# A change to a kernel

A Trainium2 kernel in raw Bass. Each change is traced through the code before it is run; then its result is given, and at the end why.

## The inputs

From the reference program:

~~~python
D_MODEL = 2048
BATCH = 1
SEQ = 256
DEPTH = 2
DEC_BATCH = 8
DEC_SEQ = 1
PAST_LEN = 2048
PAGE_SIZE = 128
N_EVEN = (DEPTH + 1) // 2
N_ODD = DEPTH // 2
MIX_W = D_MODEL
GLA_HEADS = 4
GLA_W = MIX_W // 2
GLA_DV = GLA_W // GLA_HEADS
GLA_KEY_W = GLA_W // 2
GLA_DK = GLA_KEY_W // GLA_HEADS
GLA_GATE_RANK = 16
GLA_GATE_TEMP = 16.0
POOL_W = MIX_W - GLA_W
POOL_WINDOWS = (2, 4, 8, 16)
POOL_GROUPS = len(POOL_WINDOWS)
POOL_GC = POOL_W // POOL_GROUPS
POOL_PAST = max(POOL_WINDOWS) - 1
EVEN_IN = 2 * GLA_KEY_W + 2 * GLA_W + GLA_GATE_RANK + POOL_W
HGRN_W = MIX_W // 2
HGRN_DK = 128
HGRN_HEADS = HGRN_W // HGRN_DK
HGRN_DV = HGRN_W // HGRN_HEADS
CONF_W = MIX_W - HGRN_W
CONV_W = 31
CONV_PAST = CONV_W - 1
ODD_IN = 4 * HGRN_W + 2 * CONF_W
D_FF = 4 * D_MODEL
LA_CHUNK = 64
EPS = 1e-6
MIN_GATE = 1e-30
kernel_name = 'hybrid_gla_pool_hgrn2_conformer_decode_step'
~~~

The reference program's inputs, by name, type and shape:

~~~text
x_prompt: float32 [1, 256, 2048]
x_sample: float32 [8, 1, 2048]
c_prompt: float32 [1, 2048]
c_sample: float32 [8, 2048]
state_gla: float32 [1, 8, 4, 128, 256]
state_pool: float32 [1, 8, 15, 1024]
state_hgrn: float32 [1, 8, 8, 128, 128]
state_conv: float32 [1, 8, 30, 1024]
w_ada: float32 [2, 2048, 12288]
b_ada: float32 [2, 12288]
norm_mix: float32 [2, 2048]
norm_mlp: float32 [2, 2048]
norm_final: float32 [2048]
ev_w_in: float32 [1, 2048, 4112]
ev_w_gate_up: float32 [1, 16, 512]
ev_b_gate: float32 [1, 512]
ev_gla_norm: float32 [1, 256]
ev_pool_w: float32 [1, 4, 256, 256]
ev_pool_scale: float32 [1, 1024]
ev_w_out: float32 [1, 2048, 2048]
od_w_in: float32 [1, 2048, 6144]
od_lb_raw: float32 [1, 1024]
od_hgrn_norm: float32 [1, 128]
od_conv_w: float32 [1, 31, 1024]
od_conv_b: float32 [1, 1024]
od_ln_g: float32 [1, 1024]
od_ln_b: float32 [1, 1024]
od_w_out: float32 [1, 2048, 2048]
mlp_w_up: float32 [2, 2048, 8192]
mlp_w_down: float32 [2, 8192, 2048]
~~~

## The kernel

This version passes the check below. Parts that the changes do not touch are left out, as marked.

~~~python
from contextlib import ExitStack
import numpy as np
import concourse.bass as bass
from concourse import mybir
F32 = mybir.dt.float32
F32R = mybir.dt.float32r
I32 = mybir.dt.int32
U8 = mybir.dt.uint8
ALU = mybir.AluOpType
ACT = mybir.ActivationFunctionType
AX = mybir.AxisListType
P = 128
D = 2048
KT = D // P
TP = 256
NS = 8
T = TP + NS
NC = NS + 1
GC = 256
MT = GC // P
UK = 4
NU = KT // UK
UW = UK * GC
CH = 128
NCH = TP // CH
LEVELS = 7
HG = 4
DK = 128
WINDOWS = (2, 4, 8, 16)
POOL_PAST = 15
TAPS = 31
CONV_PAST = 30
EPS = 1e-6
MIN_GATE = 1e-30
TWO60 = float(2 ** 60)
FF_CHUNKS = 4
POOL_TAIL = POOL_PAST + NS
CONV_TAIL = CONV_PAST + NS
VA = {"norm_mix": 0, "norm_mlp": 32, "norm_final": 64}
VB = {"ev_b_gate": 0, "ev_gla_norm": 4, "ev_pool_scale": 6, "od_lb_raw": 14, "od_hgrn_norm": 22,
      "od_conv_b": 23, "od_ln_g": 31, "od_ln_b": 39}
VB_ROWS = 47
SH1, SC1, G1, SH2, SC2, G2 = range(0, 96, 16)
def make_plan():
# ... lines 45 to 51 left out
    for name, kind, count in order:
        plan[name] = (kind, count, g, a)
        g += count
        a += {"ada": count, "gemm": 0, "mixed": 2}[kind]
    return plan
PLAN = make_plan()
FILLS = {"ada0b": {"gate": 1, "past": 2, "vt0": 1, **{f"kv0_{b}": 1 + b % 2 for b in range(NS)},
# ... lines 59 to 64 left out
def fills(count, point):
    for name, points in FILLS.items():
        for _ in range(points.get(point, 0)):
            yield name, (count.next() - 1) % 32
def constants():
    s, t = np.arange(CH)[:, None], np.arange(CH)[None, :]
    masks = np.zeros((CH, LEVELS, CH), np.int32)
    for lv in range(LEVELS):
        h = 1 << lv
        masks[:, lv, :] = (s // (2 * h) == t // (2 * h)) & (s % (2 * h) < h) & (t % (2 * h) >= h)
    inv = np.zeros((P, len(WINDOWS), 16), np.float32)
    for g, w in enumerate(WINDOWS):
        inv[:, g, :] = 1.0 / np.minimum(np.arange(16) + 1, w).astype(np.float32)
    return {"ident": np.eye(P, dtype=np.float32), "masks": masks.reshape(CH, LEVELS * CH),
            "inv_count": inv.reshape(P, -1)}
START_BANKS = 2 + KT
CONSTS = len(VA) + len(VB) + 1
SMALL_OUTS = 9
CHUNK_GROUPS = (20, 16)
OPAIRS = [0, 4, 6, 8]
class Count:
    def __init__(self):
        self.n = 0
    def next(self):
        self.n += 1
        return self.n
def build(nc, io, out):
    stack = ExitStack()
    with stack:
        used = [(nc.sbuf_base + 31) // 32 * 32]
        def at(name, shape, dt, offset):
            return nc.alloc_sbuf_tensor_at(name, shape, dt, offset=offset)
        def sb(name, shape, dt=F32):
            size = int(np.prod(shape[1:])) * (1 if dt == U8 else 4)
            offset = used[0]
            used[0] += (size + 31) // 32 * 32
            assert used[0] <= nc.sbuf_top, (name, used[0], nc.sbuf_top)
            return at(name, shape, dt, offset)
        def arena(size):
            offset = used[0]
            used[0] += (size + 31) // 32 * 32
            assert used[0] <= nc.sbuf_top
            return offset
        def sem(name):
            return stack.enter_context(nc.semaphore(name))
        x = sb("x", [P, KT, T])
        raw = sb("raw", [P, 2, NU, UW])
        w_hi = sb("w_hi", [P, NU, UW], F32R)
        w_lo = sb("w_lo", [P, NU, UW], F32R)
        mod = sb("mod", [P, 2, 96, NC])
        amod = sb("amod", [P, KT, NC])
        CW = 2 * NC
# ... lines 117 to 191 left out
        AW = KT * 16 + P - 16
# ... lines 193 to 196 left out
        ps = stack.enter_context(nc.psum_tensor("ps", [P, 4, 512], F32))
        pm = stack.enter_context(nc.psum_tensor("pm", [P, 4, 512], F32))
# ... lines 199 to 201 left out
        split_used = sem("split_used")
        evacuated = sem("evacuated")
        turned = sem("turned")
        mod_ready = sem("mod_ready")
# ... lines 206 to 306 left out
        HEADS = [dict(layer=0, nv=8, dv=256, q=0, k=4, v=8, bufs=2),
                 dict(layer=1, nv=4, dv=128, q=0, k=8, v=16, bufs=4),
                 dict(layer=1, nv=4, dv=128, q=4, k=12, v=20, bufs=4)]
        SETS = 1 + LEVELS
        BANKS_Z = 2 * KT
        def halves(t, w):
            v = t.rearrange("p h (n s w) -> p h n s w", s=2, w=w)
            return v[:, :, :, 0, :], v[:, :, :, 1, :]
        def kv_bank(q, b, o):
            dv = HEADS[q]["dv"]
            return pm[:, o // 512 if dv == 256 else b % 2, o % 512:o % 512 + dv]
        def state(q, b):
            n = HG * HEADS[q]["dv"]
            at_ = (b % HEADS[q]["bufs"]) * n
            return st[:, at_ // 1024, at_ % 1024:at_ % 1024 + n]
        def transfers(q, b):
            i = b % HEADS[q]["bufs"]
            before = sum(len(range(i, NS, HEADS[r]["bufs"])) for r in range(q) if i < HEADS[r]["bufs"])
            return before + b // HEADS[q]["bufs"] + 1
        def bank2(p):
            return ps[:, MT * p:MT * p + MT, 0:T]
        block = stack.enter_context(nc.Block())
        @block.sync
        def _(sp):
            def group(g, p, view, col, k0):
                for h in range(2):
                    if not isinstance(g, int) or g >= 2:
                        sp.wait_ge(lo_ready, NU * (g - 2) + (2 * h + 2))
                    sp.dma_start(raw[:, p, 2 * h:2 * h + 2, :].rearrange("p u (k n) -> p (u k) n", n=GC),
                                 view[:, bass.ds(k0 + 8 * h, 8), bass.ds(col, GC)]).then_inc(raw_in[p][h], 16)
            def phase(count, g, view, col, k0=0, between=None):
                peel = 1 if count == 2 or (isinstance(g, int) and g == 0) else 0
                for i in range(2 * peel):
                    group(g + i, i, view, col(i), k0)
                if between:
                    between()
                if count // 2 > peel:
                    with sp.Fori(0, count // 2 - peel) as j:
                        for p in range(2):
                            i = 2 * j + (2 * peel + p)
                            group(g + i, p, view, col(i), k0)
            def kview(w):
                return w.rearrange("(k p) n -> p k n", p=P)
            def static_phase(name, view, col, k0=0):
                phase(PLAN[name][1], PLAN[name][2], view, col, k0)
# ... lines 352 to 354 left out
            def x_in():
                sp.dma_start(x_rows[:, :, :], io["x_prompt"][0].rearrange("(c p) d -> p c d", p=P)).then_inc(rows_in, 16)
                sp.dma_start(xs_rows[:, :], io["x_sample"].rearrange("b t d -> (b t) d")).then_inc(rows_in, 16)
            ada = [kview(io["w_ada"][l]) for l in range(2)]
            up = [kview(io["mlp_w_up"][l]) for l in range(2)]
            down = [kview(io["mlp_w_down"][l]) for l in range(2)]
            phase(PLAN["ada0a"][1], 0, ada[0], lambda i: i * GC, between=x_in)
            g0 = PLAN["in0"][2]
            w = kview(io["ev_w_in"][0])
            phase(12, g0, w, lambda i: i * GC)
            phase(4, g0 + 12, w, lambda i: (12 + i) * GC + 16)
            static_phase("ada0b", ada[0], lambda i: (16 + i) * GC)
            static_phase("out0", kview(io["ev_w_out"][0]), lambda i: i * GC)
            def mlp_layer(l):
                g0 = PLAN["up0_0" if l == 0 else "up1_0"][2]
                with sp.Fori(0, FF_CHUNKS) as f:
                    g = g0 + CHUNK_GROUPS[l] * f
                    for b in range(2):
                        view, k0 = (up[l], 0) if b == 0 else (down[l], f * KT)
                        col = (lambda i: f * D + i * GC) if b == 0 else (lambda i: i * GC)
                        if l == 0:
                            for i in range(2):
                                group(g + 2 * i, 0, view, col(i), k0)
                                group(g + (2 * i + 1), 1, ada[1], (4 * f + (2 * b + i)) * GC, 0)
                            phase(6, g + 4, view, lambda i: col(i + 2), k0)
                            g = g + 10
                        else:
# ... lines 382 to 384 left out
            w = kview(io["od_w_in"][0])
            static_phase("glu", w, lambda i: (16 + i) * GC)
            static_phase("in1", w, lambda i: i * GC)
            static_phase("ada1b", ada[1], lambda i: (16 + i) * GC)
            static_phase("out1", kview(io["od_w_out"][0]), lambda i: i * GC)
            mlp_layer(1)
            for r in range(3):
# ... lines 392 to 401 left out
        def _(pool):
            steps = Count()
            def step(ins):
                ins.then_inc(pool_step, 1)
                pool.wait_ge(pool_step, steps.next())
# ... lines 407 to 421 left out
            def scales(r):
                pool.wait_ge(amod_ready, r + 1)
                pool.wait_ge(rstd_ready, r + 1)
                pool.wait_ge(x_ready, (0, 8, 40, 48)[r] + 1) if r else pool.wait_ge(tr_taken, START_BANKS)
                for k in range(1, KT, 2):
                    if k >= 5:
                        pool.wait_ge(h_ready, KT * r + k - 3)
                    step(nc.gpsimd.tensor_tensor(hs[:, k % 4, :], x[:, k, 0:TP], rstd[:, 0:TP], ALU.mult))
                    nc.gpsimd.tensor_tensor(hs[:, k % 4, :], hs[:, k % 4, :], amod[:, k, 0:1].broadcast_to([P, TP]),
                                            ALU.mult).then_inc(hs_odd, 1)
# ... lines 432 to 439 left out
                def load(b):
                    pool.dma_start(state(q, b).rearrange("p (h v) -> p h v", h=HG),
                                   src[b, hsl].rearrange("h k v -> k h v")).then_inc(st_in[b % nb], 16)
# ... lines 443 to 453 left out
            def prompt_state(q):
                h = HEADS[q]
                name, hsl = ("new_gla_prompt", slice(0, HG)) if h["layer"] == 0 else ("new_hgrn_prompt", slice(h["q"], h["q"] + HG))
                pool.wait_ge(s2_ready, q + 1)
                pool.dma_start(out[name][0, 0, hsl].rearrange("h k v -> k h v"),
                               s2[:, 0:HG * h["dv"]].rearrange("p (h v) -> p h v", h=HG)).then_inc(small_out, 16)
# ... lines 460 to 464 left out
            pool.wait_ge(masks_in, 32)
            pool.wait_ge(evacuated, PLAN["in0"][2] + 16)
            pool.wait_ge(alr_psum, 1)
            pool.dma_start(pastu[:, :], io["state_pool"][0].rearrange("b r c -> (b r) c")).then_inc(past_in, 16)
            states_first = None
            u = z[:, 24:32, 0:TP]
            for g, w in enumerate(WINDOWS):
# ... lines 472 to 480 left out
                nc.gpsimd.tensor_tensor(d[:, :, 0:16], src[:, :, 0:16], inv, ALU.mult)
                step(nc.gpsimd.tensor_scalar(d[:, :, 16:TP], src[:, :, 16:TP], 1.0 / w, None, ALU.mult))
                nc.gpsimd.tensor_tensor(d, d, u[:, 2 * g:2 * g + 2, :], ALU.subtract).then_inc(pool_d, 1)
            states(0)
            pool.wait_ge(tail_ready, 1)
            pool.dma_start(out["new_pool_prompt"][0, 0], tail[0:POOL_PAST, :]).then_inc(small_out, 16)
            pool.dma_start(out["new_pool_sample"][0, :, POOL_PAST - 1, :], tail[POOL_PAST:POOL_TAIL, :]).then_inc(small_out, 16)
            prompt_state(0)
            scales(1)
            pool.wait_ge(pool_psum, 4)
            pool.dma_start(cw_rows[:, :], io["od_conv_w"][0]).then_inc(aw_in, 16)
            scales(2)
            pool.wait_ge(split_used, NU * (PLAN["in1"][2] + 16))
            pool.dma_start(pastc[:, :, :], io["state_conv"][0].rearrange("(a b) r c -> (b r) a c", b=4)).then_inc(past_in, 16)
            pool.wait_ge(tail_ready, 2)
            pool.dma_start(out["new_conv_prompt"][0, 0], tail[0:CONV_PAST, :]).then_inc(small_out, 16)
            pool.dma_start(out["new_conv_sample"][0, :, CONV_PAST - 1, :], tail[CONV_PAST:CONV_TAIL, :]).then_inc(small_out, 16)
            for q in (1, 2):
                states(q)
                prompt_state(q)
            scales(3)
        @block.tensor
        def _(pe):
            def products(g, p, xh, xl, ready):
                pe.wait_ge(evacuated, g - 1)
                for u in range(NU):
                    ready(u)
                    pe.wait_ge(lo_ready, NU * g + (u + 1))
                    for m in range(MT):
                        acc = ps[:, MT * p + m, 0:T]
                        for kk in range(UK):
                            k = UK * u + kk
                            cols = slice(kk * GC + m * P, kk * GC + (m + 1) * P)
                            nc.tensor.matmul(acc, w_hi[:, u, cols], xh[:, k, :], start=(k == 0), stop=False)
                            nc.tensor.matmul(acc, w_hi[:, u, cols], xl[:, k, :], start=False, stop=False)
                            last = nc.tensor.matmul(acc, w_lo[:, u, cols], xh[:, k, :], start=False, stop=(k == KT - 1))
                    last.then_inc(split_used, 1)
            def clear_sums():
                nc.tensor.matmul(pm[:, 0, 0:T], ones[:, :], zero[:, :].broadcast_to([P, T]), start=True, stop=False,
                                 skip_group_check=True)
            def sums(norm, i, parity):
                pe.wait_ge(sq_ready, norm + i + 1)
                for m in range(MT):
                    last = nc.tensor.matmul(pm[:, 0, 0:T], ones[:, :], sq[:, parity, m, :], start=False,
                                            stop=False, skip_group_check=True)
                last.then_inc(ss_done, 1)
            def gemm(count, g, xh, xl, ready, norm=None):
                if norm is None:
                    with pe.Fori(0, count // 2) as j:
                        for p in range(2):
                            products(g + 2 * j + p, p, xh, xl, ready)
                    return
                for p in range(2):
                    products(g + p, p, xh, xl, ready)
                clear_sums()
                sums(norm, 0, 0)
                with pe.Fori(0, count // 2 - 1) as j:
                    for p in range(2):
                        i = 2 * j + (2 + p)
                        products(g + i, p, xh, xl, ready)
                        sums(norm, i - 1, 1 - p)
                sums(norm, count - 1, 1)
            def mixed(a, g, xh, xl, ready, norm=None):
                def ready_after_ada(u):
                    if u == 0:
                        pe.wait_ge(mod_ready, a + 2)
                    ready(u)
                products(g, 0, xh, xl, ready)
                ada_group(a, g + 1, 1, turn_last=False)
                products(g + 2, 0, xh, xl, ready)
                if norm:
                    clear_sums()
                    sums(norm, 0, 0)
                pe.wait_ge(evacuated, g + 2)
                ada_turn(a, 1)
                ada_group(a + 1, g + 3, 1, turn_last=False)
                products(g + 4, 0, xh, xl, ready)
                if norm:
                    sums(norm, 1, 1)
                pe.wait_ge(evacuated, g + 4)
                ada_turn(a + 1, 1)
                products(g + 5, 1, xh, xl, ready_after_ada)
                if norm:
                    sums(norm, 2, 0)
                with pe.Fori(0, 2) as j:
                    for p in range(2):
                        i = 2 * j + (4 + p)
                        products(g + 2 + i, p, xh, xl, ready)
                        if norm:
                            sums(norm, i - 1, 1 - p)
                if norm:
                    sums(norm, 7, 1)
            def ada_turn(a, p):
                pe.wait_ge(mod_ready, a - 1) if not isinstance(a, int) or a >= 2 else None
                for m in range(MT):
                    last = nc.tensor.matmul(ps[:, MT * p + 1, m * NC:(m + 1) * NC], mod_rows[:, p, m * P:(m + 1) * P],
                                            sel[:, :], start=True, stop=True)
                last.then_inc(turned, 1)
            def ada_group(a, g, p, turn_last=True):
                if not isinstance(g, int) or g >= 2:
                    pe.wait_ge(evacuated, g - 1)
                for u in range(NU):
                    pe.wait_ge(lo_ready, NU * g + (u + 1))
                    for kk in range(UK):
                        k = UK * u + kk
                        rows = c_hl[:, k * CW:k * CW + P]
                        for part, first in ((w_hi, True), (w_lo, False)):
                            last = nc.tensor.matmul(ps[:, MT * p, 0:GC], rows, part[:, u, kk * GC:(kk + 1) * GC],
                                                    start=(k == 0 and first), stop=(k == KT - 1 and not first))
                    last.then_inc(split_used, 1)
                if turn_last:
                    pe.wait_ge(evacuated, g)
                    ada_turn(a - 1, 1 - p)
            def ada_end(a, g):
                pe.wait_ge(evacuated, g)
                ada_turn(a - 1, 1)
            filled_in = Count()
            def fill(point):
                for name, j in fills(filled_in, point):
                    _, count, g0, a0 = PLAN[name]
                    if j:
                        ada_group(a0 + j - 1, g0 + j - 1, (j - 1) % 2, turn_last=j > 1)
            def fill_end(name):
                _, count, g0, a0 = PLAN[name]
                ada_group(a0 + count - 1, g0 + count - 1, 1)
                ada_end(a0 + count, g0 + count)
            def turn(dst, src, rows):
                return nc.tensor.transpose(dst, src, ident[0:rows, 0:rows])
            pe.wait_ge(ident_in, 16)
            pe.wait_ge(c_silu, 1)
            for k in range(KT):
                last = turn(pm[:, 1, k * NC:(k + 1) * NC], cs_rows[:, k * P:(k + 1) * P], NC)
            last.then_inc(tr_ready, 1)
            pe.wait_ge(filled, 1)
            pe.wait_ge(tr_taken, 1)
            ada_group(0, 0, 0, turn_last=False)
            ada_group(1, 1, 1)
            pe.wait_ge(const_in, 16 * CONSTS)
            turn(pm[:, 0, 0:80], va_rows[:, :], 80)
            turn(pm[:, 0, 80:80 + VB_ROWS], vb_rows[:, :], VB_ROWS)
            turn(pm[:, 0, 128:224], ba_rows[:, 0, :], 96)
            turn(pm[:, 0, 224:320], ba_rows[:, 1, :], 96).then_inc(tr_ready, 1)
            pe.wait_ge(rows_in, 32)
            pe.wait_ge(tr_taken, 2)
            def first_squares(r):
                for i in (2 * r, 2 * r + 1):
                    pe.wait_ge(sq_ready, i + 1)
                    for m in range(MT):
                        last = nc.tensor.matmul(pm[:, 0, 0:T], ones[:, :], sq[:, i % 2, m, :], start=(i + m == 0),
                                                stop=(i + m == KT // 2), skip_group_check=True)
                    last.then_inc(ss_done, 1)
# ... lines 632 to 648 left out
            def h_wait(n):
                return lambda u: pe.wait_ge(h_ready, KT * n + UK * (u + 1))
            pe.wait_ge(mod_ready, PLAN["ada0b"][3])
            gemm(12, PLAN["in0"][2], h_hi, h_lo, h_wait(0))
# ... lines 653 to 665 left out
            fill("gate")
            pe.wait_ge(evacuated, PLAN["in0"][2] + 16)
            pe.wait_ge(gz_ready, 1)
            for j in range(8):
# ... lines 670 to 679 left out
            def recurrence(q):
# ... lines 681 to 700 left out
                def kv(b):
                    if b == NS:
                        return
                    pe.wait_ge(kmask_ready, NS * q + b + 1)
                    earlier = b - ahead
                    if earlier > 0:
                        pe.wait_ge(st_ready, NS * q + earlier)
                    for h in range(HG):
                        o = h * dv
                        last = nc.tensor.matmul(kv_bank(q, b, o), kmask[:, b % 2, h * DK:(h + 1) * DK],
                                                v8[:, o:o + dv], start=True, stop=True)
                    last.then_inc(kv_psum, 1)
# ... lines 713 to 796 left out
            def mix_wait(n):
                return lambda u: pe.wait_ge(mix_ready, 4 * n + (3 if u == 0 else 4))
            pe.wait_ge(mod_ready, PLAN["up0_0"][3])
            gemm(8, PLAN["out0"][2], h_hi, h_lo, mix_wait(0), norm=8)
            def mlp_layer(l, hw, norms):
                _, _, g0, a0 = PLAN["up0_0" if l == 0 else "up1_0"]
                def chunk(f, norm):
                    g, a = g0 + CHUNK_GROUPS[l] * f, a0 + 4 * f
                    def hidden(u):
                        pe.wait_ge(hid_ready, 8 * (FF_CHUNKS * l + f) + (2 * (u + 1) + 1))
                    if l == 0:
                        mixed(a, g, h_hi, h_lo, hw)
                        mixed(a + 2, g + 10, f_hi, f_lo, hidden, norm=norm)
                    else:
                        gemm(8, g, h_hi, h_lo, hw)
                        gemm(8, g + 8, f_hi, f_lo, hidden, norm=norm)
                with pe.Fori(0, FF_CHUNKS - 1) as f:
                    chunk(f, None)
                chunk(FF_CHUNKS - 1, norms)
            mlp_layer(0, h_wait(1), 16)
# ... lines 817 to 879 left out
        def _(act):
            steps = Count()
            def step(ins):
                ins.then_inc(act_step, 1)
                act.wait_ge(act_step, steps.next())
            def hi(g, u, p):
                if u % 2 == 0:
                    act.wait_ge(raw_in[p][u // 2], 8 * (g - p) + 16)
                if not isinstance(g, int) or g:
                    act.wait_ge(split_used, NU * g + u - (NU - 1))
                nc.scalar.activation(w_hi[:, u, :], raw[:, p, u, :], ACT.Copy).then_inc(hi_ready, 1)
            def split(g, p):
                for u in range(NU):
                    hi(g, u, p)
            def hi_phase(count, g, after=None, last_next=None):
                def body(i, p, nxt):
                    if nxt is not None:
                        split(nxt, 1 - p)
                    if after:
                        after(i, p)
                with act.Fori(0, count // 2 - 1) as j:
                    for p in range(2):
                        body(2 * j + p, p, g + 2 * j + (p + 1))
                body(count - 2, 0, g + (count - 1))
                body(count - 1, 1, last_next)
            def mixed(g, after, last_next):
                split(g + 1, 1)
                if after:
                    after(0, 0)
                split(g + 2, 0)
                split(g + 3, 1)
                if after:
                    after(1, 1)
                split(g + 4, 0)
                for i in range(2, 8):
                    split(g + (i + 3) if i < 7 else last_next, (i + 1) % 2)
                    if after:
                        after(i, i % 2)
            filled_in = Count()
            def fill(point):
                for name, j in fills(filled_in, point):
                    split(PLAN[name][2] + j, j % 2)
            def square(norm, x0):
                def f(i, p):
                    act.wait_ge(x_ready, x0 + i + 2)
                    act.wait_ge(ss_done, norm + i - 1)
                    k = 2 * i
                    nc.scalar.activation(sq[:, p, :, :], x[:, bass.ds(k, 2), :], ACT.Square).then_inc(sq_ready, 1)
                return f
            def rms(r, sums, tail_only=False):
                act.wait_ge(ss_done, sums)
                step(nc.scalar.activation(lnv[:, :], pm[:, 0, 0:T], ACT.Ln, bias=eps_t[:, :], scale=1.0 / D))
                nc.scalar.activation(rstd[:, :], lnv[:, :], ACT.Exp, scale=-0.5).then_inc(rstd_ready, 1)
            def modulate(r, l, sh):
                act.wait_ge(t8_ready, r + 1)
                nc.scalar.activation(h_hi[:, :, TP:T], t8[:, :, :], ACT.Copy).then_inc(h8_hi, 1)
                for k in range(KT):
                    act.wait_ge((hs_even, hs_odd)[k % 2], KT // 2 * r + k // 2 + 1)
                    nc.scalar.activation(h_hi[:, k, 0:TP], hs[:, k % 4, :], ACT.Identity,
                                         bias=mod[:, l, sh + k, 0:1]).then_inc(hh_ready, 1)
# ... lines 940 to 943 left out
            nc.scalar.activation(c_hl[:, 0:KT * CW].rearrange("p (k n) -> p k n", n=CW)[:, :, 0:NC],
                                 pm[:, 1, 0:KT * NC].rearrange("p (k n) -> p k n", n=NC), ACT.Copy).then_inc(c_high, 1)
            split(0, 0)
            split(1, 1)
            for r in range(5):
                if r < 4:
                    split(2 + r, r % 2)
                for i in (2 * r - 2, 2 * r - 1) if r else ():
                    act.wait_ge(tr_taken, 2 + 2 * i + 2)
# ... lines 953 to 958 left out
            with act.Fori(0, PLAN["ada0a"][1] // 2 - 3) as j:
                for p in range(2):
                    split(2 * j + (6 + p), p)
            g0 = PLAN["in0"][2]
            split(g0, 0)
            modulate(0, 0, SH1)
            act.wait_ge(aw_in, 48)
# ... lines 966 to 972 left out
            fill("gate")
            act.wait_ge(evacuated, g0 + 16)
            nc.scalar.activation(z[:, 0:4, :], z[:, 0:4, :], ACT.Copy, scale=float(DK) ** -0.5).then_inc(q_scaled, 1)
            act.wait_ge(tail_psum, 1)
# ... lines 977 to 1032 left out
            def mix_high(n, batches):
                for i, (dst, src) in enumerate(batches):
                    if i >= 2:
                        act.wait_ge(mix_f32, n + i - 1)
                    nc.scalar.activation(h_hi[:, dst:dst + 4, :], z[:, src:src + 4, :], ACT.Copy).then_inc(mix_hi, 1)
# ... lines 1038 to 1060 left out
            g1 = PLAN["out0"][2]
            split(g1, 0)
            a1 = PLAN["up0_0"][2]
            hi_phase(8, g1, after=square(8, 0), last_next=a1)
            rms(1, 16)
            modulate(1, 0, SH2)
            def mlp_layer(l, norm, x0, after_next):
                g0 = PLAN["up0_0" if l == 0 else "up1_0"][2]
                def chunk(f, after, next_up):
                    g = g0 + CHUNK_GROUPS[l] * f
                    if l == 0:
                        mixed(g, None, g + 10)
                        mixed(g + 10, after, g + 20 if next_up else after_next)
                    else:
                        hi_phase(8, g, last_next=g + 8)
                        hi_phase(8, g + 8, after=after, last_next=g + 16 if next_up else after_next)
                with act.Fori(0, FF_CHUNKS - 1) as f:
                    chunk(f, None, True)
                chunk(FF_CHUNKS - 1, square(norm, x0), False)
            mlp_layer(0, 16, 32, PLAN["glu"][2])
# ... lines 1081 to 1083 left out
            hi_phase(8, g2, last_next=g2 + 8)
            act.wait_ge(evacuated, g2 + 8)
            nc.scalar.activation(z[:, 40:48, :], z[:, 40:48, :], ACT.Sigmoid).then_inc(gb_sig, 1)
            act.preload_act_table_set("natural_log_exp_and_others")
# ... lines 1088 to 1103 left out
            nc.scalar.activation(z[:, 40:48, :], z[:, 40:48, :], ACT.Silu).then_inc(cv_ready, 1)
            act.wait_ge(evacuated, g3 + 16)
            nc.scalar.activation(z[:, 24:32, :], z[:, 24:32, :], ACT.Silu).then_inc(silu_ready, 1)
            for q in (1, 2):
# ... lines 1108 to 1114 left out
                act.preload_act_table_set("natural_log_exp_and_others")
                act.wait_ge(ln_in, q)
                nc.scalar.activation(gz[:, :, :], gz[:, :, :], ACT.Ln)
                nc.scalar.activation(logp[:, :, :], logp[:, :, :], ACT.Ln).then_inc(ln_out, 1)
                if q == 2:
                    fill("gates2")
                recurrence(q)
            act.wait_ge(o_ready, OPAIRS[3])
            act.wait_ge(o8_taken, 3)
            nc.scalar.activation(z[:, 0:8, :], z[:, 16:24, :], ACT.Square).then_inc(osq_ready, 1)
            for r in range(2):
                act.wait_ge(oss_psum, 2 + r)
                rs = z[:, 8 + 4 * r:12 + 4 * r, :]
                step(nc.scalar.activation(rs, pm[:, :, 0:T], ACT.Ln, bias=eps_t[:, :], scale=1.0 / 128))
                nc.scalar.activation(rs, rs, ACT.Exp, scale=-0.5).then_inc(ors_ready, 1)
            fill("oss1")
            act.wait_ge(cv_ready, 1)
            act.wait_ge(s2_ready, 3)
            act.wait_ge(small_out, 16 * SMALL_OUTS)
            mix_high(2, [(8, 40), (12, 44), (0, 16), (4, 20)])
            g4 = PLAN["out1"][2]
            split(g4, 0)
            hi_phase(8, g4, after=square(24, 40), last_next=g4 + 8)
            rms(3, 32)
            modulate(3, 1, SH2)
            mlp_layer(1, 32, 72, None)
            rms(4, 40)
            for r in range(3):
                for b in range(4):
                    act.wait_ge(y_psum, 4 * r + b + 1)
                    rows, dst = (P, y_rows[:, r, b * 512:(b + 1) * 512]) if r < 2 else (NS, ys_rows[:, b * 512:(b + 1) * 512])
                    nc.scalar.activation(dst, pm[0:rows, b, :], ACT.Copy).then_inc(y_taken, 1)
        @block.vector
        def _(dve):
            steps = Count()
            def step(ins):
                ins.then_inc(dve_step, 1)
                dve.wait_ge(dve_step, steps.next())
            def lo(n, u, p):
                dve.wait_ge(hi_ready, NU * n + (u + 1))
                nc.vector.tensor_tensor(w_lo[:, u, :], raw[:, p, u, :], w_hi[:, u, :].bitcast(F32),
                                        ALU.subtract).then_inc(lo_ready, 1)
            def split(n, p, work=None):
                for u in range(NU):
                    lo(n, u, p)
                    if work:
                        work(u)
            def lo_phase(count, n, evac, last_next=None, loop_work=None):
                def body(i, p, nxt, work=None):
                    if nxt is not None:
                        split(nxt, 1 - p, work)
                    elif work:
                        for u in range(NU):
                            work(u)
                    evac(i, p, n + i)
                def work(j, p):
                    return (lambda s: loop_work(j, NU * p + s)) if loop_work else None
                with dve.Fori(0, count // 2 - 1) as j:
                    for p in range(2):
                        i = 2 * j + p
                        body(i, p, n + i + 1, work(j, p))
                i = count - 2
                body(i, 0, n + i + 1, work(i // 2, 0))
                body(i + 1, 1, last_next, work(i // 2, 1))
            def mixed(a, n, evac, last_next):
                split(n + 1, 1)
                evac(0, 0, n)
                split(n + 2, 0)
                ada_rows(n + 1, 1)
                split(n + 3, 1)
                evac(1, 0, n + 2)
                ada_add(a, 1)
                split(n + 4, 0)
                ada_rows(n + 3, 1)
                for i in range(2, 8):
                    split(n + (i + 3) if i < 7 else last_next, (i + 1) % 2)
                    evac(i, i % 2, n + (i + 2))
                    if i == 2:
                        ada_add(a + 1, 1)
            def ada_rows(g, p):
                dve.wait_ge(split_used, NU * g + NU)
                nc.vector.tensor_copy(mod_rows[:, p, :], ps[0:CW, MT * p, 0:GC]).then_inc(evacuated, 1)
            def ada_add(a, p):
                dve.wait_ge(turned, a + 1)
                nc.vector.tensor_tensor(modf[:, bass.ds(2 * a, 2), :],
                                        ps[:, MT * p + 1, 0:MT * NC].rearrange("p (m n) -> p m n", n=NC),
                                        badaf[:, bass.ds(2 * a, 2)].unsqueeze(2).broadcast_to([P, 2, NC]),
                                        ALU.add).then_inc(mod_ready, 1)
            def ada_group(a, g, p, before=2):
                split(g, p)
                if before:
                    ada_rows(g - 1, 1 - p)
                if before > 1:
                    ada_add(a - 2, p)
            def ada_end(a, g):
                ada_rows(g - 1, 1)
                ada_add(a - 2, 0)
                ada_add(a - 1, 1)
            filled_in = Count()
            def fill(point):
                for name, j in fills(filled_in, point):
                    _, count, g0, a0 = PLAN[name]
                    ada_group(a0 + j, g0 + j, j % 2, before=min(j, 2))
            def fill_end(name):
                _, count, g0, a0 = PLAN[name]
                ada_end(a0 + count, g0 + count)
            modf = mod[:, :, :, :].rearrange("p l m n -> p (l m) n")
            badaf = bada[:, :, :].rearrange("p l m -> p (l m)")
            def z_evac(z0):
                def f(i, p, g):
                    dve.wait_ge(split_used, NU * g + NU)
                    off = (z0 + 2 * i) * T
                    nc.vector.tensor_copy(zf[:, bass.ds(off, MT * T)].rearrange("p (a t) -> p a t", a=MT),
                                          bank2(p)).then_inc(evacuated, 1)
                return f
            def up_evac(h):
                def f(i, p, g):
                    dve.wait_ge(split_used, NU * g + NU)
                    dve.wait_ge(hid_ready, h + i + 1)
                    nc.vector.tensor_scalar(hid[:, :, :], bank2(p), 0.0, None, ALU.max).then_inc(evacuated, 1)
                    dve.wait_ge(evacuated, g + 1)
                    nc.vector.tensor_tensor(hid[:, :, :], hid[:, :, :], hid[:, :, :], ALU.mult).then_inc(hid_sq, 1)
                    dve.wait_ge(hid_sq, h + i + 1)
                    k = 2 * i
                    nc.vector.tensor_copy(f_hi[:, bass.ds(k, 2), :], hid[:, :, :]).then_inc(hid_hi, 1)
                    dve.wait_ge(hid_hi, h + i + 1)
                    nc.vector.tensor_tensor(f_lo[:, bass.ds(k, 2), :], hid[:, :, :],
                                            f_hi[:, bass.ds(k, 2), :].bitcast(F32), ALU.subtract).then_inc(hid_ready, 1)
                return f
            def res_evac(r, l, gate):
                def f(i, p, g):
                    dve.wait_ge(split_used, NU * g + NU)
                    dve.wait_ge(x_ready, r + i + 1)
                    k = 2 * i
                    nc.vector.tensor_tensor(g8[:, :, :], bank2(p)[:, :, TP:T], mod[:, l, bass.ds(gate + k, 2), 1:NC],
                                            ALU.mult).then_inc(gate8_done, 1)
                    for m in range(MT):
                        xa = x[:, bass.ds(k + m, 1), 0:TP].rearrange("p a t -> p (a t)")
                        ga = mod[:, l, bass.ds(gate + k + m, 1), 0:1].rearrange("p a t -> p (a t)")
                        last = nc.vector.scalar_tensor_tensor(xa, ps[:, MT * p + m, 0:TP], ga, xa, ALU.mult, ALU.add)
                    last.then_inc(evacuated, 1)
                    dve.wait_ge(gate8_done, r + i + 1)
                    x8 = x[:, bass.ds(k, 2), TP:T]
                    nc.vector.tensor_tensor(x8, x8, g8[:, :, :], ALU.add).then_inc(x_ready, 1)
                return f
            def gains(r, l, norm0, sc):
                nc.vector.scalar_tensor_tensor(
                    amod[:, :, :], mod[:, l, sc:sc + KT, :], 1.0,
                    va[:, norm0:norm0 + KT].unsqueeze(2).broadcast_to([P, KT, NC]), ALU.add, ALU.mult).then_inc(amod_ready, 1)
                dve.wait_ge(amod_ready, r + 1)
            def modulate(r, l, sh):
                dve.wait_ge(rstd_ready, r + 1)
                step(nc.vector.tensor_tensor(t8[:, :, :], x[:, :, TP:T], amod[:, :, 1:NC], ALU.mult))
                step(nc.vector.tensor_tensor(t8[:, :, :], t8[:, :, :],
                                             rstd[:, TP:T].unsqueeze(1).broadcast_to([P, KT, NS]), ALU.mult))
                nc.vector.tensor_tensor(t8[:, :, :], t8[:, :, :], mod[:, l, sh:sh + KT, 1:NC], ALU.add).then_inc(t8_ready, 1)
                def scale(k):
                    if k % 2:
                        return
                    nc.vector.scalar_tensor_tensor(hs[:, k % 4, :], x[:, k, 0:TP], amod[:, k, 0:1], rstd[:, 0:TP],
                                                   ALU.mult, ALU.mult).then_inc(hs_even, 1)
                def low(k):
                    dve.wait_ge(hh_ready, KT * r + k + 1)
                    nc.vector.scalar_tensor_tensor(h_lo[:, k, 0:TP], hs[:, k % 4, :], mod[:, l, sh + k, 0:1],
                                                   h_hi[:, k, 0:TP].bitcast(F32), ALU.add, ALU.subtract).then_inc(h_ready, 1)
                for k in range(3):
                    scale(k)
                dve.wait_ge(h8_hi, r + 1)
                nc.vector.tensor_tensor(h_lo[:, :, TP:T], t8[:, :, :], h_hi[:, :, TP:T].bitcast(F32), ALU.subtract)
                for k in range(KT):
                    low(k)
                    if k + 3 < KT:
                        if k:
                            dve.wait_ge(h_ready, KT * r + k)
                        scale(k + 3)
            nc.vector.memset(ones[:, :], 1.0)
            nc.vector.memset(zero[:, :], 0.0)
            nc.vector.memset(c_hl[:, KT * CW:].bitcast(F32), 0.0)
            nc.vector.memset(eps_t[:, :], EPS).then_inc(filled, 1)
            nc.vector.memset(hid[:, :, :], 0.0).then_inc(hid_ready, 1)
            nc.vector.memset(g8[:, :, :], 0.0).then_inc(x_ready, 1)
            dve.wait_ge(c_high, 1)
            c_parts = c_hl[:, 0:KT * CW].rearrange("p (k n) -> p k n", n=CW)
            nc.vector.tensor_tensor(c_parts[:, :, NC:CW], pm[:, 1, 0:KT * NC].rearrange("p (k n) -> p k n", n=NC),
                                    c_parts[:, :, 0:NC].bitcast(F32), ALU.subtract).then_inc(tr_taken, 1)
            nc.vector.tensor_tensor(sel[:, :], ident[0:CW, 0:NC], ident[0:CW, NC:CW], ALU.add)
            ada_group(0, 0, 0, before=0)
            ada_group(1, 1, 1, before=1)
            dve.wait_ge(tr_ready, 2)
            nc.vector.tensor_copy(va[:, :], pm[:, 0, 0:80])
            nc.vector.tensor_copy(vb[:, :], pm[:, 0, 80:80 + VB_ROWS])
            nc.vector.tensor_copy(bada[:, :, :], pm[:, 0, 128:320].rearrange("p (l m) -> p l m", l=2)).then_inc(tr_taken, 1)
            for r in range(4):
                for k in range(4 * r, 4 * r + 4):
                    dve.wait_ge(tr_ready, 3 + k)
                    nc.vector.tensor_copy(x[:, k, :], pm[:, 1 + k % 3, 0:T]).then_inc(tr_taken, 1)
                ada_group(2 + r, 2 + r, r % 2)
            dve.wait_ge(masks_in, 32)
            nc.vector.tensor_copy(masks[:, :, :], mask_rows[:, :, :])
            dve.wait_ge(tr_taken, 2)
            raw_lb = vb[:, VB["od_lb_raw"]:VB["od_lb_raw"] + 8]
            nc.vector.tensor_tensor(lb[:, :], raw_lb, raw_lb, ALU.subtract).then_inc(filled, 1)
            dve.wait_ge(lb_exp, 1)
            step(nc.vector.reciprocal(oml[:, :], sm[:, :]))
            step(nc.vector.tensor_tensor(sm[:, :], sm[:, :], oml[:, :], ALU.mult))
            step(nc.vector.tensor_tensor(lb[:, :], sm[:, :], sm[:, :], ALU.subtract))
            step(nc.vector.tensor_scalar(oml[:, :], lb[:, :], -1.0, 1.0, ALU.mult, ALU.add))
            count = PLAN["ada0a"][1]
            with dve.Fori(0, count // 2 - 3) as j:
                for p in range(2):
# ... lines 1325 to 1328 left out
            n0 = PLAN["in0"][2]
            split(n0, 0)
            modulate(0, 0, SH1)
            dve.wait_ge(h_ready, KT)
# ... lines 1333 to 1342 left out
            for h in range(HG):
                last = nc.vector.tensor_scalar(logp[:, h, :], pm[:, h, 0:T], vb[:, b0 + h:b0 + h + 1], None, ALU.add)
            last.then_inc(gz_ready, 1)
            dve.wait_ge(gz_ready, 1)
# ... lines 1347 to 1352 left out
            step(nc.vector.scalar_tensor_tensor(lpf, lpf, 0.0, glf, ALU.min, ALU.subtract))
            nc.vector.tensor_scalar(lpf, lpf, 1.0 / 16.0, None, ALU.mult).then_inc(logp_ready, 1)
            fill("gate")
            dve.wait_ge(past_psum, 1)
            dve.wait_ge(evacuated, PLAN["in0"][2] + 16)
            for g, w in enumerate(WINDOWS):
                b = g // 2
# ... lines 1360 to 1389 left out
                def differ(lv):
                    w = 1 << lv
                    left, _ = halves(logp[:, :, 0:TP], w)
                    dl, _ = halves(dec[:, lv % 2, :, :], w)
                    mid = left[:, :, :, w - 1:w].broadcast_to([P, HG, TP // (2 * w), w])
                    nc.vector.tensor_tensor(dl, mid, left, ALU.subtract).then_inc(dif_ready, 1)
# ... lines 1396 to 1452 left out
            def mix_low(n, batches):
                for i, (dst, src) in enumerate(batches):
                    dve.wait_ge(mix_hi, n + i + 1)
                    nc.vector.tensor_tensor(h_lo[:, dst:dst + 4, :], z[:, src:src + 4, :],
                                            h_hi[:, dst:dst + 4, :].bitcast(F32), ALU.subtract).then_inc(mix_ready, 1)
# ... lines 1458 to 1472 left out
            n1 = PLAN["out0"][2]
            split(n1, 0)
            a1, m1 = PLAN["up0_0"][2:4]
            dve.wait_ge(mod_ready, m1)
# ... lines 1477 to 1481 left out
                def chunk(f, last_chunk):
                    g, a = g0 + CHUNK_GROUPS[l] * f, a0 + 4 * f
                    up_e, down_e = up_evac(8 * (FF_CHUNKS * l + f)), res_evac(r0 + 8 * f, l, G2)
                    if l == 0:
                        mixed(a, g, up_e, g + 10)
                        mixed(a + 2, g + 10, down_e, after_next if last_chunk else g + 20)
                    else:
                        lo_phase(8, g, up_e, last_next=g + 8)
                        lo_phase(8, g + 8, down_e, last_next=after_next if last_chunk else g + 16)
# ... lines 1491 to 1505 left out
            PER_BLOCK = TAPS + 1
            def conv(j, s):
# ... lines 1508 to 1510 left out
                for shift in range(4 * s, min(4 * s + 4, TAPS)):
# ... lines 1512 to 1517 left out
                    elif shift == 1:
                        dve.wait_ge(conv_step, base)
                        nc.vector.tensor_scalar(a, src, 0.0, None, ALU.mult).then_inc(conv_zero, 1)
                        dve.wait_ge(conv_zero, j + 1)
                        ins = nc.vector.scalar_tensor_tensor(a[:, 1:TP], src[:, 0:TP - 1], wt, a[:, 1:TP], ALU.mult, ALU.add)
# ... lines 1523 to 1531 left out
            for j in range(8):
# ... lines 1533 to 1540 left out
                cb = VB["od_conv_b"] + j
                nc.vector.tensor_scalar(o_, o_, vb[:, cb:cb + 1], None, ALU.add).then_inc(cv_done, 1)
            dve.wait_ge(ln_mean, 1)
            dve.wait_ge(conv_step, 1 + 8 * PER_BLOCK)
# ... lines 1545 to 1554 left out
            for q in (1, 2):
                zk = HEADS[q]["k"]
                dve.wait_ge(sig_ready, q)
                for h in range(HG):
                    c = HEADS[q]["q"] + h
                    nc.vector.tensor_scalar(z[:, zk + h, :], z[:, zk + h, :], oml[:, c:c + 1], None, ALU.mult)
                    last = nc.vector.tensor_scalar(logp[:, h, :], logp[:, h, :], oml[:, c:c + 1], lb[:, c:c + 1], ALU.mult, ALU.add)
                last.then_inc(k_ready, 1)
                dve.wait_ge(k_ready, q)
                nc.vector.tensor_scalar(gzf, lpf, MIN_GATE, 1.0 / TWO60, ALU.max, ALU.max)
                step(nc.vector.tensor_scalar(lpf, lpf, MIN_GATE, TWO60, ALU.max, ALU.mult))
                nc.vector.tensor_scalar(lpf, lpf, 1.0, None, ALU.min).then_inc(ln_in, 1)
                dve.wait_ge(ln_out, q)
                nc.vector.tensor_tensor(lpf, lpf, gzf, ALU.add).then_inc(logp_ready, 1)
# ... lines 1569 to 1582 left out
            n4 = PLAN["out1"][2]
            split(n4, 0)
            dve.wait_ge(mod_ready, 96)
            lo_phase(8, n4, res_evac(40, 1, G1), last_next=n4 + 8)
            gains(3, 1, VA["norm_mlp"] + KT, SC2)
            modulate(3, 1, SH2)
            mlp_layer(1, 48, None)
            dve.wait_ge(rstd_ready, 5)
            for k in range(KT):
                c = VA["norm_final"] + k
                nc.vector.scalar_tensor_tensor(x[:, k, :], x[:, k, :], va[:, c:c + 1], rstd[:, :], ALU.mult, ALU.mult).then_inc(y_ready, 1)
INPUTS = ["x_prompt", "x_sample", "c_prompt", "c_sample", "state_gla", "state_pool", "state_hgrn", "state_conv",
# ... lines 1595 to 1597 left out
OUTPUTS = [("y_prompt", (1, 256, 2048)), ("y_sample", (8, 1, 2048)),
# ... lines 1599 to 1602 left out
def kernel(**inputs):
# ... lines 1604 to 1607 left out
    for name, a in list((n, inputs[n]) for n in INPUTS) + list(constants().items()):
        a = np.ascontiguousarray(a)
        arrays[f"in_{name}"] = a
        io[name] = nc.dram_tensor(f"in_{name}", a.shape, mybir.dt.from_np(a.dtype), kind="ExternalInput").ap()
    for name, shape in OUTPUTS:
        out[name] = nc.dram_tensor(f"out_{name}", shape, F32, kind="ExternalOutput").ap()
    build(nc, io, out)
    r = run_bass_kernel_spmd(nc, [arrays], core_ids=[0])
    return tuple(r.results[0][f"out_{name}"] for name, _ in OUTPUTS)
~~~

## The check

Each version is built for the chip and then run in the instruction-level simulator with its race detector on. The run must end, and the outputs must be finite and agree with the reference within bounds. A version can fail by a data race, a semaphore race, a deadlock, NaN or inf, wrong values, a read of memory that it has not written, or a refusal by the build. The simulator fills memory that was never written with NaN and refuses most reads of bytes that still belong to an earlier tile.

## Change 1, to the kernel above

~~~diff
--- before.py
+++ after.py
@@ -545,20 +545,23 @@
                     if u == 0:
                         pe.wait_ge(mod_ready, a + 2)
                     ready(u)
+                def ready_and_turn(b, rows):
+                    def f(u):
+                        ready(u)
+                        if u == NU - 1:
+                            pe.wait_ge(evacuated, rows)
+                            ada_turn(b, 1)
+                    return f
                 products(g, 0, xh, xl, ready)
                 ada_group(a, g + 1, 1, turn_last=False)
-                products(g + 2, 0, xh, xl, ready)
+                products(g + 2, 0, xh, xl, ready_and_turn(a, g + 2))
                 if norm:
                     clear_sums()
                     sums(norm, 0, 0)
-                pe.wait_ge(evacuated, g + 2)
-                ada_turn(a, 1)
                 ada_group(a + 1, g + 3, 1, turn_last=False)
-                products(g + 4, 0, xh, xl, ready)
+                products(g + 4, 0, xh, xl, ready_and_turn(a + 1, g + 4))
                 if norm:
                     sums(norm, 1, 1)
-                pe.wait_ge(evacuated, g + 4)
-                ada_turn(a + 1, 1)
                 products(g + 5, 1, xh, xl, ready_after_ada)
                 if norm:
                     sums(norm, 2, 0)
@@ -1177,20 +1180,23 @@
                 body(i, 0, n + i + 1, work(i // 2, 0))
                 body(i + 1, 1, last_next, work(i // 2, 1))
             def mixed(a, n, evac, last_next):
+                def rest(g):
+                    for u in range(1, NU):
+                        lo(g, u, 0)
                 split(n + 1, 1)
-                evac(0, 0, n)
-                split(n + 2, 0)
+                evac(0, 0, n, lambda: lo(n + 2, 0, 0))
+                rest(n + 2)
                 ada_rows(n + 1, 1)
                 split(n + 3, 1)
-                evac(1, 0, n + 2)
                 ada_add(a, 1)
-                split(n + 4, 0)
+                evac(1, 0, n + 2, lambda: lo(n + 4, 0, 0))
+                rest(n + 4)
                 ada_rows(n + 3, 1)
                 for i in range(2, 8):
                     split(n + (i + 3) if i < 7 else last_next, (i + 1) % 2)
-                    evac(i, i % 2, n + (i + 2))
                     if i == 2:
                         ada_add(a + 1, 1)
+                    evac(i, i % 2, n + (i + 2))
             def ada_rows(g, p):
                 dve.wait_ge(split_used, NU * g + NU)
                 nc.vector.tensor_copy(mod_rows[:, p, :], ps[0:CW, MT * p, 0:GC]).then_inc(evacuated, 1)
@@ -1228,12 +1234,14 @@
                                           bank2(p)).then_inc(evacuated, 1)
                 return f
             def up_evac(h):
-                def f(i, p, g):
+                def f(i, p, g, between=None):
                     dve.wait_ge(split_used, NU * g + NU)
                     dve.wait_ge(hid_ready, h + i + 1)
                     nc.vector.tensor_scalar(hid[:, :, :], bank2(p), 0.0, None, ALU.max).then_inc(evacuated, 1)
                     dve.wait_ge(evacuated, g + 1)
                     nc.vector.tensor_tensor(hid[:, :, :], hid[:, :, :], hid[:, :, :], ALU.mult).then_inc(hid_sq, 1)
+                    if between:
+                        between()
                     dve.wait_ge(hid_sq, h + i + 1)
                     k = 2 * i
                     nc.vector.tensor_copy(f_hi[:, bass.ds(k, 2), :], hid[:, :, :]).then_inc(hid_hi, 1)
@@ -1242,7 +1250,7 @@
                                             f_hi[:, bass.ds(k, 2), :].bitcast(F32), ALU.subtract).then_inc(hid_ready, 1)
                 return f
             def res_evac(r, l, gate):
-                def f(i, p, g):
+                def f(i, p, g, between=None):
                     dve.wait_ge(split_used, NU * g + NU)
                     dve.wait_ge(x_ready, r + i + 1)
                     k = 2 * i
@@ -1253,6 +1261,8 @@
                         ga = mod[:, l, bass.ds(gate + k + m, 1), 0:1].rearrange("p a t -> p (a t)")
                         last = nc.vector.scalar_tensor_tensor(xa, ps[:, MT * p + m, 0:TP], ga, xa, ALU.mult, ALU.add)
                     last.then_inc(evacuated, 1)
+                    if between:
+                        between()
                     dve.wait_ge(gate8_done, r + i + 1)
                     x8 = x[:, bass.ds(k, 2), TP:T]
                     nc.vector.tensor_tensor(x8, x8, g8[:, :, :], ALU.add).then_inc(x_ready, 1)
~~~

### Trace

1. The diff, hunk by hunk.
 - PE `mixed`: adds `ready_and_turn`. `ada_turn(a, 1)` and its wait `evacuated >= g+2` move inside `products(g+2)` at u=3. The same happens to `ada_turn(a+1, 1)` with `evacuated >= g+4` inside `products(g+4)`. Touched: `ps` banks 0, 1 and 3, `mod_rows[:, 1]`, `turned`, `mod_ready`.
 - DVE `mixed`: `lo(n+2, 0, 0)` moves into the middle of `evac(0, 0, n)`, and `lo(n+4, 0, 0)` into `evac(1, 0, n+2)`. `rest` issues u=1..3. `ada_add(a)` and `ada_add(a+1)` each move ahead of an evac.
 - `up_evac`: optional `between`, after the square and before the `hid_sq` wait.
 - `res_evac`: optional `between`, after `last.then_inc(evacuated, 1)` and before the `x8` add that increments `x_ready`.

2. PE: may the turn sit inside open accumulation groups? `products(g+2, 0)` accumulates in `ps` banks 0 and 1. The turn writes `ps[:, MT * p + 1, ...]` with p=1, which is bank 3, with `start=True`. On trn2 the Trainium skill's PSUM page limits the clearing of written bits to the 2 KiB bank holding the output, so the partial sums in banks 0 and 1 keep their bits. The turn uses its own stationary operand, `mod_rows`, and later matmuls name theirs again.

3. Who else holds bank 3 when turn a writes it? Its last reader in the running order is the p=1 evac of group g-1. `ada_group(a, g+1, 1)` already waited `evacuated >= g`, which covers that read. `mod_rows[:, 1]` is written by `ada_rows(n+1, 1)`, whose increment raises `evacuated` to g+2, exactly the moved wait. Source and destination are ordered.

4. Does the moved PE wait close a cycle with DVE? Take g=n=100. PE at u=3 of group 102 waits `evacuated >= 102`. DVE gives that in `ada_rows(101, 1)`, which follows `evac(100)` and `rest(102)`. `lo(102, 3)` needs `hi(102, 3)`, whose wait is `split_used >= 4*102+3-3 = 408`: all of group 101. PE finished group 101 before entering 102. `ada_rows(101)` also needs 408. No cycle there.

5. The moved `ada_add(a)` comes after `split(103, 1)`. `hi(103, 3)` waits `split_used >= 412`, all of group 102, so turn a has been issued and done. `ada_add(a)` waits `turned >= a+1`, already met. The turn's own wait is `mod_ready >= a-1`, met by `ada_add(a-2)` from an earlier pair.

6. Turn a+1 overwrites bank 3 in the same columns that `ada_add(a)` reads. It waits only `mod_ready >= a`, one short of `ada_add(a)`. Its other wait is `evacuated >= g+4`, raised by `ada_rows(n+3, 1)`. DVE issues that after `ada_add(a)`, and the DVE queue is strict FIFO with the next op held until the pipe empties. `evac(n+2)` also stands between, and its `hid_sq`, `hid_hi` or `gate8_done` waits are in the same stream. The read precedes the overwrite. `ada_rows(n+3)` rewriting `mod_rows[:, 1]` is behind `ada_add(a)`, which waited for turn a.

7. `ada_add(a+1)` ahead of `evac(2, 0, n+4)`: `split(n+5)` needs `split_used` for all of n+4, so turn a+1 is done. `products(g+5, 1)` writes banks 2 and 3 and still waits `mod_ready >= a+2` at u=0, given by this add. The earlier position only supplies it sooner.

8. `up_evac` with `between`. Inside `evac(0, 0, n)`, `lo(n+2, 0, 0)` waits `hi_ready >= 4(n+2)+1`. ACT's `hi(n+2, 0)` needs `split_used >= 4(n+1)+1`, the first slice of `ada_group(g+1)`. That group needs `evacuated >= g` and `lo_ready` for n+1, both given before this evac. In ACT's `mixed(g, None, g+10)` there is no `after`, so `split(g+2, 0)` directly follows `split(g+1, 1)`. The up half runs.

9. The same for `evac(1, 0, n+2)`: `lo(n+4, 0, 0)` needs the first slice of `ada_group(g+3)`, whose wait is `evacuated >= g+2`, already given by `ada_rows(n+1)`. No cycle while `after` is None, which holds for the up and down halves of chunks f=0,1,2.

10. Now the down half of the last chunk of layer 0. ACT calls `chunk(FF_CHUNKS - 1, square(norm, x0), False)`, reaching `mixed(g + 10, after, ...)` with `after = square(16, 32)`. Is ACT's order compatible with the new `between`? Its order is `split(g+1, 1)`, then `after(0, 0)`, then `split(g+2, 0)`, with that inner g being n, the down base.

11. `after(0, 0)` runs `act.wait_ge(x_ready, x0 + i + 2)`, i.e. `x_ready >= 34`. The first memset on `g8` makes `x_ready` 1, and each `res_evac` waits `r + i + 1` and then increments once. Layer 1 is printed as `mlp_layer(1, 48, None)` on DVE against x0=72 on ACT, and 48+8*3=72 fits. For layer 0 the DVE call is left out. Eight evacs of out0 plus three down chunks of eight give 1+8+24=33 before this evac, which agrees with x0=32. So 34 arrives only from the `x8` add of this very `evac(0)`.

12. DVE in `evac(0, 0, n)`: the `evacuated` increment, then `between()`, which is `lo(n+2, 0, 0)` with `dve.wait_ge(hi_ready, NU * n' + (u + 1))`, n'=n+2, giving 4(n+2)+1. Only after it comes the `x8` add with `.then_inc(x_ready, 1)`.

13. Can `hi_ready` reach 4(n+2)+1 by any other increment? It counts ACT's `hi` calls, four a group, in group order. Through `split(n+1, 1)` the total is 4(n+2). The next is `hi(n+2, 0)`, sitting behind ACT's `x_ready` wait. The DVE stream is likewise in order, so the `x8` add cannot pass its wait. ACT waits for DVE's add and DVE waits for ACT's next slice. Before the change the whole evac preceded `split(n+2, 0)`, so ACT was released.

14. Could something else raise `x_ready` or break the loop? `x_ready` is incremented only by that memset and by `res_evac` in the printed lines, and the other engines only wait on it. The second inserted piece has the same form: `after(1, 1)` waits 35 and stands before `split(g+4, 0)`, while `evac(1)` holds `lo(n+4, 0, 0)` before its add. It is never reached.

15. Weighing. The moved turns and adds stay ordered, and the first chunks run with `after` None. The last down half of layer 0 stops on every schedule, with ACT at `x_ready >= 34` and DVE at `hi_ready >= 4(n+2)+1`. No race or bad operand was found on the way there. The forecast is a hang.

Verdict before the run: it deadlocks (chance of passing: 3 in 100).

### Result

The version deadlocked.

~~~text
DeadlockException: Deadlock detected!
simulate(): machine quiescent with 51 timeline(s) still parked — deadlock:
  core 0 I-1277: parked on SemWait { wait: SyncWait { sync_type: semaphore, id: 127, ant_name: Some("amod_ready"), wait_mode: sem_ge_imm, wait_value: Some(3), wait_reg: None }, receive_overhead_ns: 8 }
  core 0 I-13300: parked on SemWait { wait: SyncWait { sync_type: semaphore, id: 122, ant_name: Some("x_ready"), wait_mode: sem_ge_imm, wait_value: Some(34), wait_reg: None }, receive_overhead_ns: 4 }
  core 0 I-16794: parked on SemWait { wait: SyncWait { sync_type: semaphore, id: 104, ant_name: Some("hi_ready"), wait_mode: sem_ge_imm, wait_value: Some(577), wait_reg: None }, receive_overhead_ns: 7 }
  core 0 I-19606: parked on SemWait { wait: SyncWait { sync_type: semaphore, id: 105, ant_name: Some("lo_ready"), wait_mode: sem_ge_reg, wait_value: None, wait_reg: Some("SP_tmp_668") }, receive_overhead_ns: 0 }
[cut]
~~~

## Trying a fix

Step 13 has it: `x_ready` 34 is ACT's wait in `after(0, 0)`; `hi_ready` 577 = 4·144+1 is DVE's in `between()`, so n = 142. The cut list's `amod_ready` and `lo_ready` waits follow. ACT must issue slice zero before each `after`, including step 14's second site.

~~~diff
--- before.py
+++ after.py
@@ -907,12 +907,14 @@
                 body(count - 1, 1, last_next)
             def mixed(g, after, last_next):
+                def split_around(n, i):
+                    hi(n, 0, 0)
+                    if after:
+                        after(i, i)
+                    for u in range(1, NU):
+                        hi(n, u, 0)
                 split(g + 1, 1)
-                if after:
-                    after(0, 0)
-                split(g + 2, 0)
+                split_around(g + 2, 0)
                 split(g + 3, 1)
-                if after:
-                    after(1, 1)
-                split(g + 4, 0)
+                split_around(g + 4, 1)
                 for i in range(2, 8):
                     split(g + (i + 3) if i < 7 else last_next, (i + 1) % 2)
~~~

`hi(g+2, 0, 0)` needs only the first slice of `ada_group(g+1)`, and `hi(g+4, 0, 0)` only that of `ada_group(g+3)`. Neither needs the pending `x8` add, so both DVE waits clear and 34 and 35 follow. PE's first sum precedes group g+3, but its square is issued earlier. Counts, slots and parities stay. The remaining risk is a race the hang hid, above all around the moved turns in bank 3; steps 3 and 6 order them. Chance of passing: 88 in 100.

The patched version passed the check.

The run confirms that the cycle is gone; it was not run on a chip. The patch cures the fault and keeps each hunk, giving up only the squares' place ahead of slice zero. "needs only the first slice" is false: `hi` also waits on `raw_in`. "must issue slice zero before each `after`" is too strong: from i=2 no `between` is passed. That the `amod_ready` wait follows was a guess at left-out lines.

## Why change 1 failed

The rule comes from the code: each engine's block waits in program order, so an increment placed behind a wait cannot feed it. Before the change DVE issued the whole of `evac(0, 0, n)`, `x8` add included, before waiting for the first slice of group n+2, and that released ACT. A chip would hang as well, since both waits are real semaphore waits (not run).

The trace in hindsight. Right cause. Steps 10 to 13 decided it. Step 6 is false in "with the next op held until the pipe empties": the Trainium skill's VectorE page says a next op that is not held starts earlier. The order of `ada_add(a)` before the bank 3 overwrite therefore rests on the queue's order together with the operations and waits issued between the two, not on that clause; the patched version keeps that order and the simulator accepted it, which settles nothing about a chip. Step 11's 33 rested on the left-out DVE call for layer 0; the reported waits confirm the position. Step 9's view that the chunks with `after` None run is borne out by where the run stopped. No second fault showed.

To carry over. When a wait is moved ahead of an increment, check whether any engine must see that increment before it can satisfy the wait. In a shared helper do so for every caller, including the last chunk, where an optional callback such as `after` adds a wait before the work now demanded.
